# A change to a kernel

A Trainium2 kernel in raw Bass. Each change is traced through the code before it is run; then its result is given, and at the end why.

## The inputs

From the reference program:

~~~python
D_MODEL = 1024
BATCH = 1
SEQ = 256
DEPTH = 1
DEC_BATCH = 8
DEC_SEQ = 4
PAST_LEN = 2048
PAGE_SIZE = 128
H_A = 4
DK_A = 128
DV_A = 128
D_A = H_A * DK_A
DV_TOT_A = H_A * DV_A
HGRN_CHUNK = 64
H_B = 8
HD_B = 64
D_B = H_B * HD_B
LORA_W = 64
LORA_A = 64
LORA_G = 128
RW_START = 2 * D_A + 2 * DV_TOT_A
RW_COLS = 3 * D_B + LORA_W + LORA_A + LORA_G
GATE_START = RW_START + RW_COLS
D_IN = GATE_START + 2 * D_MODEL
N_EXPERTS = 32
TOP_K = 4
D_FF = 1024
SWIGLU_LIMIT = 7.0
SWIGLU_ALPHA = 1.702
MOE_BLOCK = 128
EPS = 1e-6
RWKV_GN_EPS = 64e-5
kernel_name = "hgrn2_rwkv7_gated_moe_decode_step"
_drawn_inputs = setup_inputs
def setup_inputs(seed: int = 0) -> dict:
    key = jax.random.key(seed)
    ks = jax.random.split(key, 32)
    def nrm(k, shape, scale):
        return jax.random.normal(k, shape, jnp.float32) * scale
    return {
        "x_prompt": nrm(ks[0], (BATCH, SEQ, D_MODEL), 1.0),
        "x_sample": nrm(ks[1], (DEC_BATCH, DEC_SEQ, D_MODEL), 1.0),
        "state_hgrn": nrm(ks[2], (DEPTH, DEC_BATCH, H_A, DK_A, DV_A), 0.5),
        "state_rwkv": nrm(ks[3], (DEPTH, DEC_BATCH, H_B, HD_B, HD_B), 0.3),
        "state_shift": nrm(ks[4], (DEPTH, DEC_BATCH, D_MODEL), 1.0),
        "norm1_w": 1.0 + nrm(ks[5], (DEPTH, D_MODEL), 0.02),
        "w_in": nrm(ks[6], (DEPTH, D_MODEL, D_IN), D_MODEL ** -0.5),
        "hgrn_lb_logits": nrm(ks[7], (DEPTH + 1, D_A), 0.5),
        "hgrn_gnorm_w": 1.0 + nrm(ks[8], (DEPTH, DV_A), 0.02),
        "rwkv_mu": jax.random.uniform(ks[9], (DEPTH, RW_COLS), jnp.float32),
        "rwkv_w0": nrm(ks[10], (DEPTH, D_B), 0.5),
        "rwkv_w2": nrm(ks[11], (DEPTH, LORA_W, D_B), 0.5 * LORA_W ** -0.5),
        "rwkv_a0": nrm(ks[12], (DEPTH, D_B), 0.1),
        "rwkv_a2": nrm(ks[13], (DEPTH, LORA_A, D_B), 0.5 * LORA_A ** -0.5),
        "rwkv_g2": nrm(ks[14], (DEPTH, LORA_G, D_B), LORA_G ** -0.5),
        "rwkv_k_k": 0.85 + nrm(ks[15], (DEPTH, D_B), 0.02),
        "rwkv_k_a": 1.0 + nrm(ks[16], (DEPTH, D_B), 0.02),
        "rwkv_r_k": nrm(ks[17], (DEPTH, H_B, HD_B), 0.1),
        "rwkv_ln_w": 1.0 + nrm(ks[18], (DEPTH, D_B), 0.02),
        "rwkv_ln_b": nrm(ks[19], (DEPTH, D_B), 0.02),
        "w_branch_a": nrm(ks[20], (DEPTH, DV_TOT_A, D_MODEL), DV_TOT_A ** -0.5),
        "w_branch_b": nrm(ks[21], (DEPTH, D_B, D_MODEL), D_B ** -0.5),
        "w_out": nrm(ks[22], (DEPTH, D_MODEL, D_MODEL), D_MODEL ** -0.5),
        "norm2_w": 1.0 + nrm(ks[23], (DEPTH, D_MODEL), 0.02),
        "router_w": nrm(ks[24], (DEPTH, D_MODEL, N_EXPERTS), D_MODEL ** -0.5),
        "router_b": nrm(ks[25], (DEPTH, N_EXPERTS), 0.01),
        "expert_w_gu": nrm(ks[26], (DEPTH, N_EXPERTS, D_MODEL, 2 * D_FF), D_MODEL ** -0.5),
        "expert_b_gu": nrm(ks[27], (DEPTH, N_EXPERTS, 2 * D_FF), 0.01),
        "expert_w_down": nrm(ks[28], (DEPTH, N_EXPERTS, D_FF, D_MODEL), D_FF ** -0.5),
        "expert_b_down": nrm(ks[29], (DEPTH, N_EXPERTS, D_MODEL), 0.01),
        "final_norm_w": 1.0 + nrm(ks[30], (D_MODEL,), 0.02),
    }
def setup_inputs(seed=0):
    import zlib
    import numpy as np
    out = dict(_drawn_inputs(seed))
    spreads = {}
    factors = {'rwkv_k_k': 3.53, 'expert_b_gu': 8.0, 'expert_b_down': 8.0, 'final_norm_w': 2.764}
    for name, (base, spread) in spreads.items():
        noise = np.random.default_rng([zlib.crc32(name.encode()), seed]).standard_normal(out[name].shape)
        drawn = base * np.exp(spread * noise) if base else spread * noise
        out[name] = __import__('jax').numpy.asarray(drawn.astype(out[name].dtype))
    for name, factor in factors.items():
        out[name] = (out[name] * factor).astype(out[name].dtype)
    return out
~~~

## The kernel

This version passes the check below. Parts that the changes do not touch are left out, as marked.

~~~python
from contextlib import ExitStack
import concourse.bass as bass
from concourse import mybir
P = 128
F32 = mybir.dt.float32
I32 = mybir.dt.int32
BF16 = mybir.dt.bfloat16
U32 = mybir.dt.uint32
ALU = mybir.AluOpType
ACT = mybir.ActivationFunctionType
AX = mybir.AxisListType
D = 1024
KT = D // P
NP_, NS = 256, 32
NB, TS = 8, 4
NT = NP_ + NS
NX = NT + NB
TILES = [(0, 128), (128, 128), (256, 32)]
# ... lines 19 to 23 left out
FM = 4 * NT
NE, TOPK = 32, 4
# ... lines 26 to 28 left out
LIMIT, ALPHA = 7.0, 1.702
W_SCALE = -0.6065306597126334
SLOTS = 64
# ... lines 32 to 35 left out
TW = 7
# ... lines 37 to 44 left out
def bcast(ap, shape):
    return ap.to_broadcast(shape)
def layer_kernel(nc, x_prompt, x_sample, state_hgrn, state_rwkv, state_shift, norm1_w, w_in, hgrn_lb_logits,
# ... lines 48 to 52 left out
    with ctx:
# ... lines 54 to 66 left out
        before = take(128)
        ones = take(128)
        rb_bc = take(32)
# ... lines 70 to 92 left out
        fm = [take(FM) for _ in range(12)]
# ... lines 94 to 125 left out
        bank = [ctx.enter_context(nc.psum_tensor(f"bank{i}", [P, 512], F32)) for i in range(8)]
# ... lines 127 to 137 left out
        ramp = ones64
# ... lines 139 to 145 left out
        xr = tm[:, 0:3 * D].rearrange("p (t d) -> p t d", t=3)
        x2 = tm[:, 3 * D:6 * D].rearrange("p (t d) -> p t d", t=3)
        res2 = fm[0][:, 0:D]
        x2T = arena[:, off3 + 5 * FM:off3 + 7 * FM]
# ... lines 150 to 154 left out
        lg, v8, i8f, gk = rtake(96), rtake(24), rtake(24), rtake(12)
        gsum, Mk, M, Rk = rtake(6), rtake(384), rtake(96), rtake(96)
        dst_e, off_e, dest, Ck = rtake(96), rtake(NE), rtake(12), rtake(NE)
        nov, ovend, ramp64, btf = rtake(NE), rtake(NE), rtake(64), rtake(64)
        wte, pmod = rtake(96), rtake(1)
# ... lines 160 to 166 stand in the diff
        braw = arena[:, off3 + 10 * FM:off3 + 10 * FM + 2 * DFF]
        bdn = fm[9][0:NE, 0:D]
        bgu3 = tm[:, CH:CH + DFF].bitcast(BF16)
# ... lines 170 to 177 left out
        def S(name):
            if name not in names:
                names[name] = sem(name)
            return names[name]
        counts = {}
        def done(ins, name):
            ins.then_inc(S(name), 1)
            counts[name] = counts.get(name, 0) + 1
            return counts[name]
        def done_wait(eng, ins, name):
            eng.wait_ge(S(name), done(ins, name))
# ... lines 189 to 195 left out
        ba, bb, wo = (w.rearrange("(k p) c -> p k c", p=P) for w in (w_branch_a[0], w_branch_b[0], w_out[0]))
        def mix_chunk(n):
            s = (n + 3) % RING_MIX if n < N_IN + 6 else n - (N_IN + 6) + RING_MIX
            slot = ring[:, s * CH:(s + 1) * CH]
            if n < N_IN:
                return slot.rearrange("p (k c) -> p k c", k=KT), v_in[:, :, starts[n]:starts[n] + CPC]
            n -= N_IN
            src, k0 = [(ba, 0), (ba, 2), (bb, 0), (bb, 2), (wo, 0), (wo, 2), (wo, 4), (wo, 6)][n]
            return slot.rearrange("p (k c) -> p k c", k=2), src[:, k0:k0 + 2, :]
# ... lines 205 to 212 left out
        def pe_w_wait(quad, s):
            nc.tensor.wait_ge(w_loaded[s % WS], quad * (16 * QUAD * ECH // WS) + 16 * (s // WS + 1))
        def acc(t):
# ... lines 216 to 221 stand in the diff
            for name, n in sizes.items():
                out[name] = at_
# ... lines 224 to 227 left out
        smp_dve = step_counts(ins=1, mask=2, z=6, uexp=2, y=2, new=4)
# ... lines 229 to 233 left out
        def _(sp):
            sp.dma_start(norm_bc[0:1, :], norm1_w).then_inc(S("norm_loaded"), 16)
            for t, (o, n) in enumerate(TILES):
                src = x_prompt[0, o:o + n, :] if t < 2 else x_sample.rearrange("b t d -> (b t) d")
                sp.dma_start(xs[0:n, t, :], src).then_inc(S(f"x_loaded{t}"), 16)
            sp.dma_start(xn[NS:NS + NB, 2, :], state_shift[0]).then_inc(S("shift_loaded"), 16)
            for n in list(range(N_IN + 4)) + [N_IN + 6, N_IN + 7, N_IN + 4, N_IN + 5]:
                if n == N_IN + 6:
                    sp.wait_ge(S("oa_done"), 3)
                    for t, (o, rows) in enumerate(TILES):
                        src = x_prompt[0, o:o + rows, :] if t < 2 else x_sample.rearrange("b t d -> (b t) d")
                        sp.dma_start(xr[0:rows, t, :], src).then_inc(S("xr_loaded"), 16)
                    sp.dma_start(norm_bc, norm2_w.partition_broadcast(P)).then_inc(S("norm_loaded"), 16)
                    sp.wait_ge(S("rws_out"), 16 * NB)
                if n >= RING_MIX and n < N_IN + 6:
                    m = n - RING_MIX
                    if m < N_IN:
                        sp.wait_ge(S("pj_done"), pj_after(m))
                    else:
                        sp.wait_ge(S("branch"), 8)
                if n == 1:
                    sp.wait_ge(S("par_loaded"), 16 * 11)
                dst, src = mix_chunk(n)
                sp.dma_start(dst, src).then_inc(ring_loaded[n % RING_MIX] if n < N_IN + 6 else wo_loaded[n - N_IN - 6], 16)
            sp.wait_ge(S("merged"), 8)
            for x in (0, 2, 3):
                sp.dma_start(braw[NE * x:NE * x + NE, :], expert_b_gu[0]).then_inc(S("braw_loaded"), 16)
            sp.dma_start(bdn, expert_b_down[0]).then_inc(S("bdn_loaded"), 16)
            sp.wait_ge(S("rwp_out"), 16)
            for s in (0, 1, 2, 3, 5):
# ... lines 264 to 270 stand in the diff
            sp.dma_start(norm_bc, final_norm_w.partition_broadcast(P)).then_inc(S("norm_loaded"), 16)
            for s in range(WS, QUAD * ECH):
                sp.wait_ge(w_used, s - WS + 1)
                w_load(sp, s // ECH, s)
            sp.wait_ge(S("blocks"), 1)
            with sp.Fori(1, sp.value_load(nblk[0:1, 1:2], min_val=NE // QUAD, max_val=BLOCKS // QUAD)) as quad:
                for j in range(QUAD):
                    e = sp.value_load(bt[0:1, bass.ds(quad * QUAD + j, 1)], min_val=0, max_val=NE - 1)
                    for s in range(j * ECH, (j + 1) * ECH):
                        sp.wait_ge(w_used, quad * (QUAD * ECH) + (s - WS + 1))
                        w_load(sp, e, s)
            for t, (o, rows) in enumerate(TILES):
                sp.wait_ge(S("xn_done"), 6 + t + 1)
                dst = y_prompt[0, o:o + rows, :] if t < 2 else y_sample.rearrange("b t d -> (b t) d")
                sp.dma_start(dst, xr[0:rows, t, :]).then_inc(S("y_out"), 16)
            sp.wait_ge(S("shift_out"), 32)
            sp.wait_ge(S("hgrn_out"), 32)
            sp.wait_ge(S("rws_out"), 16 * NB)
            sp.wait_ge(S("rwp_out"), 16)
            sp.wait_ge(S("y_out"), 48)
        @block.tensor
        def _(pe):
# ... lines 293 to 303 left out
            for t, (o, n) in enumerate(TILES):
                pe.wait_ge(S("xn_done"), t + 1)
# ... lines 306 to 403 left out
            def smp_scores():
                pe.wait_ge(S("smp_dve"), smp_dve["ins"] + 1)
# ... lines 406 to 428 left out
            def smp_solve():
                for G in range(2):
# ... lines 431 to 433 left out
                    mm(bank[4 + G][:, 0:64], PMs[:, G * 512 + 256:G * 512 + 384], stk[:, G * 192:G * 192 + 64], start=True, stop=False,
                       skip_group_check=True)
# ... lines 436 to 449 left out
                for G in range(2):
                    pe.wait_ge(S("smp_dve"), smp_dve["z"] + 4 + G + 1)
                    for hh in range(4):
# ... lines 453 to 455 left out
                        i = mm(out, stk[o, G * 192:G * 192 + 64], PMs[o, c + 3 * P:c + 3 * P + NS], start=False, stop=(G == 1),
                               skip_group_check=True)
# ... lines 458 to 486 left out
            def hgrn_prompt(t, i3):
# ... lines 488 to 517 left out
                for c in range(4):
# ... lines 519 to 522 left out
                    for h in range(HA):
                        i = mm(bank[2][C * c:C * c + C, h * P:(h + 1) * P], f4(qt, h, o + C * c, C),
                               sH[:, (g % 5) * 512 + h * P:(g % 5) * 512 + (h + 1) * P], start=False, stop=True,
                               skip_group_check=True)
                done(i, "hg_o")
            def hgrn_sample():
# ... lines 529 to 542 left out
                for b in range(NB):
                    for h in range(HA):
                        i = mm(bank[4][NS * h:NS * h + NS, 0:P], qm[:, h * NT + NS * b:h * NT + NS * b + NS],
                               s0h[:, (b * HA + h) * P:(b * HA + h + 1) * P], start=False, stop=(b == NB - 1),
                               skip_group_check=True)
# ... lines 548 to 567 left out
            for u in range(4):
# ... lines 569 to 595 left out
                for lev in range(4):
# ... lines 597 to 600 left out
                    src, dst = (PQ[:, 0:1024], PQ[:, 1024:2048])[::1 if lev % 2 else -1]
# ... lines 602 to 639 left out
                for hh in range(4):
                    out = bank[2][64 * (hh % 2):64 * (hh % 2) + 64, (hh // 2) * P:(hh // 2 + 1) * P]
                    h = 4 * G + hh
                    mm(out, wta[:, hh * P:hh * P + 64], PM[:, hh * 512 + P:hh * 512 + 256], start=(hh < 2), stop=False,
                       skip_group_check=True)
# ... lines 645 to 659 left out
                for c in range(4):
# ... lines 661 to 664 left out
                    for hh in range(4):
                        s, hp = 64 * (hh % 2), hh // 2
                        q = 2 * G + hp
                        i = mm(bank[4 + c][s:s + 64, P + hp * 64:P + (hp + 1) * 64],
                               phi[s:s + 64, c * P + hp * 64:c * P + (hp + 1) * 64],
                               s_all[s:s + 64, g * 256 + q * 64:g * 256 + (q + 1) * 64], start=False, stop=True,
                               skip_group_check=True)
                    done(i, "rw_chain")
                    for hh in range(4):
                        s, hp = 64 * (hh % 2), hh // 2
                        q = 2 * G + hp
                        i = mm(bank[2][s:s + 64, hp * P + C * c:hp * P + C * c + C],
                               s_all[s:s + 64, g * 256 + q * 64:g * 256 + (q + 1) * 64],
                               Rh[s:s + 64, hp * P + C * c:hp * P + C * c + C], start=False, stop=True,
                               skip_group_check=True)
# ... lines 680 to 697 left out
            for br in range(2):
# ... lines 699 to 704 left out
                for j in range(KT):
# ... lines 706 to 708 left out
                    for kt in range(4):
                        slot, _ = mix_chunk(N_IN + 2 * br + kt // 2)
                        i = mm(bank[n % 2][:, 0:NT], slot[:, kt % 2, j * P:(j + 1) * P],
                               (obT if br else oaT)[:, kt * NT:(kt + 1) * NT], start=(kt == 0), stop=(kt == 3))
# ... lines 713 to 716 left out
            pe.wait_ge(S("xr_loaded"), 48)
            pe.wait_ge(S("rwp_end"), 1)
# ... lines 719 to 742 stand in the diff
                    if k % 4 == 3 and (t < 2 or k == 7):
# ... lines 744 to 773 stand in the diff
                    i = mm(bank[6][0:rows, t * NE:(t + 1) * NE], (before if s == t else ones)[0:n, 0:rows],
                           M[0:n, s * NE:(s + 1) * NE], start=(s == 0), stop=(s == t))
# ... lines 776 to 782 stand in the diff
                        i = mm(bank[6][64 * h:64 * h + 64, :], sel[0:rows, t * SLOTS:(t + 1) * SLOTS],
                               x2[0:rows, t, h * 512:(h + 1) * 512], start=(t == 0), stop=(t == 2), skip_group_check=True)
                i.then_inc(S("picked"), 1)
# ... lines 786 to 792 left out
            def dn_lhs(j, r):
                return actT[:, r * P + SLOTS * j:r * P + SLOTS * (j + 1)]
# ... lines 795 to 821 stand in the diff
                    pe.wait_ge(S("rows_evac"), i * 2 + x + 1)
                    if x == 1:
                        for t, (o, rows) in enumerate(TILES):
                            ins = nc.tensor.transpose(bank[6][:, o:o + rows], gsel[0:rows, t * P:(t + 1) * P], ident[0:rows, 0:rows])
                        ins.then_inc(S("gt_T"), 1)
                    for c in range(KT):
                        if c % 2 == 0:
                            pe_w_wait(quad, s0 + c // 2)
                        w = w_slots[(s0 + c // 2) % WS][:, (c % 2) * CH:(c % 2 + 1) * CH]
                        if c == 6:
                            if x == 0:
                                pe.wait_ge(S("gsel_ready"), i + 1)
                            for q in (0, 2, 1, 3):
                                mm(bank[q % 2][64 * (q // 2):64 * (q // 2) + 64, :], ind[:, x * SLOTS:(x + 1) * SLOTS],
                                   bgu3[:, q * 512:(q + 1) * 512], start=False, stop=False, skip_group_check=True)
                        for q in (0, 2, 1, 3):
                            if c == 0 and q == 1:
                                pe.wait_ge(S("y_evac"), i * 4 + 2 * x + 2)
                            ins = mm(bank[q % 2][64 * (q // 2):64 * (q // 2) + 64, :], gu_lhs(c),
                                     w[:, q * 512:(q + 1) * 512], start=(c == 0), stop=(c == KT - 1), skip_group_check=True)
                        if c % 2 == 1:
                            ins.then_inc(w_used, 1)
                    pe.wait_ge(S("sel_ready"), i * 2 + x + 2)
# ... lines 845 to 852 stand in the diff
                    pe.wait_ge(S("act_ready"), i * 2 + x + 1)
                    for q in range(4):
                        ins = nc.tensor.transpose(bank[0][:, q * P:(q + 1) * P], act_s[:, q * P:(q + 1) * P], ident)
                    ins.then_inc(S("actT"), 1)
                    if x == 1:
                        pe.wait_ge(S("xg_evac"), i * 2 + 3)
                        pick_T()
                    pe.wait_ge(S("actT_evac"), i * 2 + x + 1)
                    for j in range(DN):
                        pe_w_wait(quad, s0 + GU + j)
                        w = w_slots[(s0 + GU + j) % WS]
                        for r in range(4):
                            for h in range(2):
                                ins = mm(bank[1][64 * h:64 * h + 64, :], dn_lhs(j, r), w[:, r * D + h * 512:r * D + (h + 1) * 512],
# ... lines 867 to 873 stand in the diff
                for p in range(2):
                    pe_pair(quad, p)
            pe.wait_ge(S("y_evac"), quads * 8 + 2)
            for t in range(3):
                done(add(t), "wo_done")
        @block.scalar
        def _(act):
            def fn(out, in_, f, **kw):
                return nc.scalar.activation(out, in_, f, **kw)
# ... lines 883 to 891 left out
            xv = xnT.rearrange("p (k t) -> p k t", k=KT)
            for t, (o, n) in enumerate(TILES):
# ... lines 894 to 898 left out
            for e in range(5):
                act.wait_ge(S("xT_done"), e + 1)
                t, k0 = e // 2, 4 * (e % 2)
# ... lines 902 to 906 left out
            act.wait_ge(S("xn_done"), 3)
# ... lines 908 to 944 left out
            def evac_ig(k):
                act.wait_ge(S("pj_done"), k + 1)
                if k < 30:
                    dst, m = (hiT, hgT)[(k - 22) // 4], (k - 22) % 4
# ... lines 949 to 1081 left out
            for u in range(4):
# ... lines 1083 to 1090 left out
                for lev in range(4):
                    act.wait_ge(S("rw_sq"), 4 * u + lev + 1)
                    d0 = 1024 * ((lev + 1) % 2 == 0)
                    for x in range(2):
                        src, dst = bank[4 + x][:, :], PQ[:, d0 + 512 * x:d0 + 512 * (x + 1)]
                        if lev == 3:
                            src, dst = (v.rearrange("p (h c) -> p h c", h=2)[:, :, P:2 * P] for v in (src, dst))
                        i = fn(dst, src, ACT.Copy)
# ... lines 1099 to 1106 left out
                done(fn(wta, bank[6][:, :], ACT.Copy), "rw_WT_evac")
# ... lines 1108 to 1113 left out
            done_wait(act, fn(PM[0:64, 0:512], bank[4][0:64, :], ACT.Copy), "rwp_end")
            act.dma_start(rwkv_p[0, 0].rearrange("h v k -> v h k"), PM[0:64, 0:512].rearrange("p (h k) -> p h k", h=HB))\
               .then_inc(S("rwp_out"), 16)
            for t, (o, rows) in enumerate(TILES):
                act.wait_ge(S("gated_T"), t + 1)
                done(fn(oaT.rearrange("p (q t) -> p q t", q=4)[:, :, o:o + rows],
# ... lines 1120 to 1129 stand in the diff
                        i = fn(res2[r, c], out, ACT.Copy)
                    done_wait(act, i, "act_step")
                    for h in range(2):
                        i = fn(sq2[r, h * 512:(h + 1) * 512], res2[r, h * 512:(h + 1) * 512], ACT.Square, accum_out=st3[r, 4 + h:5 + h])
                done_wait(act, i, "act_step")
                done_wait(act, fn(st3[r, 6 + t:7 + t], st3[r, 2 * t:2 * t + 1], ACT.Identity, bias=st3[r, 2 * t + 1:2 * t + 2]), "act_step")
                done_wait(act, fn(st3[r, 9 + t:10 + t], st3[r, 6 + t:7 + t], ACT.Ln, scale=1.0 / D, bias=epsc[r, 0:1]), "act_step")
                done(fn(st3[r, 12 + t:13 + t], st3[r, 9 + t:10 + t], ACT.Exp, scale=-0.5), "rstd")
# ... lines 1138 to 1165 stand in the diff
            nc.scalar.preload_act_table_set("sigmoid_and_others")
            def act_pair(i):
                for x in range(2):
                    if x == 1:
                        act.wait_ge(S("gt_T"), i + 1)
                        act.wait_ge(S("added"), i + 1)
                        fn(GT, bank[6][:, 0:NT], ACT.Copy).then_inc(S("gt_evac"), 1)
                    act.wait_ge(S("glu_ready"), i * 2 + x + 1)
                    fn(sig, glu, ACT.Sigmoid, scale=ALPHA).then_inc(S("sig_ready"), 1)
                    act.wait_ge(S("picked"), i * 2 + x + 2)
                    fn(xg4, picked4, ACT.Copy).then_inc(S("xg_evac"), 1)
                    def rows_T():
                        act.wait_ge(S("picked_T"), i * 2 + x + 2)
                        fn(xT, bank[6][:, :], ACT.Copy).then_inc(S("rows_evac"), 1)
# ... lines 1180 to 1182 left out
                    fn(actT, bank[0][:, :], ACT.Copy).then_inc(S("actT_evac"), 1)
# ... lines 1184 to 1186 left out
                    fn(yo[64 * x:64 * x + 64, 0:512], bank[1][0:64, :], ACT.Copy).then_inc(S("y_evac"), 1)
            act_pair(0)
            with act.Fori(1, act.value_load(nblk[0:1, 0:1], min_val=NE // 2, max_val=BLOCKS // 2)) as i:
# ... lines 1190 to 1197 stand in the diff
            def step(ins, name="dve_step"):
                done_wait(dve, ins, name)
            def pc(a, c):
# ... lines 1201 to 1204 left out
            for t, (o, n) in enumerate(TILES):
                dve.wait_ge(S("rstd"), t + 1)
                for h in range(2):
                    c = slice(h * 512, (h + 1) * 512)
                    i = v.scalar_tensor_tensor(out=xn[0:n, t, c], in0=xs[0:n, t, c], scalar=stat[0:n, 8 + t:9 + t],
                                               in1=bank[6 + h][0:n, :], op0=ALU.mult, op1=ALU.mult)
                step(i, "xn_done")
# ... lines 1212 to 1218 left out
            step(v.reciprocal(stat[:, 28:32], stat[:, 24:28]))
            step(v.tensor_tensor(lb, stat[:, 16:20], stat[:, 28:32], ALU.mult))
            step(v.tensor_tensor(omlb, stat[:, 20:24], stat[:, 28:32], ALU.mult))
            for k in range(14):
# ... lines 1223 to 1226 left out
                dst = quarter(fm[k // 4], k % 4) if k < 12 else (waT, glT)[k - 12]
# ... lines 1228 to 1295 left out
            for s, (n, mid) in enumerate(((C, C // 2 - 1), (TS, TS // 2 - 1))):
                src, dst = chunks(fm[9])[s], chunks(fm[3])[s]
# ... lines 1298 to 1427 left out
            for u in range(4):
# ... lines 1429 to 1460 left out
                for c in range(4):
# ... lines 1462 to 1464 left out
                    step(v.tensor_tensor(s_all[:, a:a + P].rearrange("p (q v) -> p q v", q=2),
                                         bank[4 + c][:, P:2 * P].rearrange("p (q v) -> p q v", q=2),
                                         bcast(gr[:, 2 * G:2 * G + 2, g:g + 1], [P, 2, 64]), ALU.mult), "rw_state")
# ... lines 1468 to 1470 left out
            for n in range(16):
                dve.wait_ge(S("branch"), n + 1)
                dve.wait_ge(S("sgate"), n // 4 + 1)
                dst, sg = mT[:, (n % 8) * NT:(n % 8 + 1) * NT], quarter(gate[n // 4], n % 4)
                if n < 8:
                    step(v.tensor_tensor(dst, bank[n % 2][:, 0:NT], sg, ALU.mult), "br_evac")
                    if n == 3:
                        ob_final(4)
                else:
                    step(v.tensor_tensor(btmp, bank[n % 2][:, 0:NT], sg, ALU.mult), "br_evac")
                    step(v.tensor_tensor(dst, dst, btmp, ALU.add), "merged")
            def onehot(out, c0, w, slots, weights=None):
                for t, (o, rows) in enumerate(TILES):
                    dst, src, s1 = out[0:rows, t * w + c0:t * w + c0 + SLOTS], ramp[0:rows, 0:SLOTS], slots[0:rows, t:t + 1]
                    if weights is None:
                        i = v.tensor_scalar(dst, src, s1, None, ALU.is_equal)
                    else:
# ... lines 1488 to 1529 stand in the diff
            step(v.tensor_copy(Ck, bank[6][:, 96:128]))
            R0, M0 = (a.rearrange("p (t e) -> p t e", t=3)[:, :, 0] for a in (Rk, M))
            step(v.scalar_tensor_tensor(out=selc, in0=R0, scalar=1.0, in1=M0, op0=ALU.add, op1=ALU.mult))
# ... lines 1533 to 1538 stand in the diff
            step(v.tensor_tensor_scan(ovend, ones[:, 0:NE], nov, 0.0, ALU.mult, ALU.add))
            le3, j3 = le.rearrange("p (j e) -> p j e", e=NE), [P, TABS - NE, NE]
            v.tensor_copy(btf[:, 0:NE], ramp[:, 0:NE])
            v.tensor_scalar(Ck[0:1, 0:OVER], ramp[0:1, 0:OVER], float(QUAD), ovend[0:1, NE - 1:NE], ALU.mult, ALU.is_lt)
            step(v.tensor_tensor(le3, bcast(ovend.unsqueeze(1), j3), bcast(ramp[:, 0:TABS - NE].unsqueeze(2), j3), ALU.is_le))
            step(v.tensor_reduce(btf[:, NE:TABS], le3, AX.X, ALU.add))
            v.tensor_reduce(gsum[0:1, 1:2], Ck[0:1, 0:OVER], AX.X, ALU.add)
            step(v.tensor_scalar(btf[:, 0:TABS], btf[:, 0:TABS], float(NE - 1), None, ALU.min))
            v.tensor_copy(bt[0:1, 0:TABS], btf[0:1, 0:TABS])
            v.tensor_scalar(nblk[0:1, 0:1], gsum[0:1, 1:2], float(QUAD // 2), float(NE // 2), ALU.mult, ALU.add)
            step(v.tensor_scalar(nblk[0:1, 1:2], gsum[0:1, 1:2], float(NE // QUAD), None, ALU.add), "blocks")
# ... lines 1550 to 1554 left out
            step(v.scalar_tensor_tensor(out=d3, in0=r3, scalar=float(SLOTS), in1=bcast(off_e.unsqueeze(1), e3),
                                        op0=ALU.is_ge, op1=ALU.mult))
            step(v.tensor_tensor(d3, d3, r3, ALU.add))
            step(v.tensor_tensor(d3, d3, bcast(ramp64[:, 0:NE].unsqueeze(1), e3), ALU.add))
            step(v.tensor_tensor(M4, M4, bcast(d3.unsqueeze(2), k4), ALU.mult))
            step(v.tensor_reduce(dest.rearrange("p (t k) -> p t k", t=3), M4, AX.X, ALU.add))
# ... lines 1561 to 1578 left out
            def dve_pair(i):
                v.tensor_copy(gselc, tab[:, bass.ds(i * (2 * TW), 2 * TW)]).then_inc(S("loop_step"), 1)
                dve.wait_ge(S("loop_step"), i * LOOP_STEPS + 1)
                for x in range(2):
                    v.tensor_scalar(ind[:, x * SLOTS:(x + 1) * SLOTS], ones[:, 0:SLOTS],
                                    gselc[:, x * TW + 6:x * TW + 7], None, ALU.mult)
                    ins = onehot(gsel, x * SLOTS, P, gselc[:, x * TW:x * TW + 3], gselc[:, x * TW + 3:x * TW + 6])
                ins.then_inc(S("gsel_ready"), 1)
                dve.wait_ge(S("gsel_ready"), i + 1)
                for x in range(2):
                    dve.wait_ge(S("picked"), i * 2 + x + 1)
                    v.tensor_copy(selc, tab[:, bass.ds(i * (2 * TW) + TW * (x + 1), 3)]).then_inc(S("loop_step"), 1)
                    dve.wait_ge(S("loop_step"), i * LOOP_STEPS + 3 * x + 2)
                    onehot(sel, 0, SLOTS, selc).then_inc(S("sel_ready"), 1)
                    dve.wait_ge(S("sel_ready"), i * 2 + x + 2)
                    dve.wait_ge(w_used, i * (2 * ECH) + (ECH * x + GU))
                    for b in range(2):
                        ins = v.tensor_scalar(by_row(glu, b), gu_half(b, 0), LIMIT, None, ALU.min)
                    ins.then_inc(S("glu_ready"), 1)
                    for b in range(2):
                        ins = v.tensor_scalar(by_row(lin, b), gu_half(b, 1), LIMIT, -LIMIT, ALU.min, ALU.max)
                    ins.then_inc(S("loop_step"), 1)
# ... lines 1601 to 1606 left out
                    v.tensor_copy(yo[64 * x:64 * x + 64, 512:1024], bank[1][64:128, :]).then_inc(S("y_evac"), 1)
                    dve.wait_ge(S("act_ready"), i * 2 + x + 1)
            dve_pair(0)
# ... lines 1610 to 1616 stand in the diff
            def step(ins, name="pool_step"):
                done_wait(pool, ins, name)
            step(g.memset(epsc[:, 0:1], EPS), "eps")
# ... lines 1620 to 1626 left out
            pool.dma_start(rb_bc, router_b.partition_broadcast(P)).then_inc(S("const_loaded"), 16)
# ... lines 1628 to 1675 left out
            for b in range(NB):
                dst, src = smp_state(S_s, state_rwkv, b)
                pool.dma_start(dst, src).then_inc(S("s0_loaded"), 16)
# ... lines 1679 to 1694 left out
            for b in range(NB):
                src, dst = smp_state(S0T, rwkv_s, b)
                pool.dma_start(dst, src).then_inc(S("rws_out"), 16)
            pool.wait_ge(S("rw_end"), 1)
            pool.dma_start(rw_sb.rearrange("p (k e) -> p k e", k=KT), router_w[0].rearrange("(k p) e -> p k e", p=P))\
# ... lines 1700 to 1703 left out
            step(g.tensor_copy(ramp, ramp_i))
            pool.wait_ge(S("rw_end"), 1)
            step(g.memset(lg, 0.0))
# ... lines 1707 to 1710 left out
            step(g.tensor_scalar(ramp64, ramp[:, 0:64], float(SLOTS), None, ALU.mult), "ramp")
            pool.wait_ge(S("braw_loaded"), 48)
            pool.wait_ge(S("wo_done"), 1)
            step(g.memset(bgu3[32:64, :], 0.0))
            step(g.tensor_copy(bgu3[0:32, :], braw[0:32, :]))
            step(g.tensor_copy(bgu3[64:128, :], braw[64:128, :]))
            for r in (slice(64, 128), slice(96, 128)):
# ... lines 1718 to 1724 stand in the diff
_INS = ("x_prompt", "x_sample", "state_hgrn", "state_rwkv", "state_shift", "norm1_w", "w_in", "hgrn_lb_logits", "hgrn_gnorm_w",
        "rwkv_mu", "rwkv_w0", "rwkv_w2", "rwkv_a0", "rwkv_a2", "rwkv_g2", "rwkv_k_k", "rwkv_k_a", "rwkv_r_k", "rwkv_ln_w",
# ... lines 1727 to 1730 left out
def kernel(**inputs):
# ... lines 1732 to 1741 left out
    for i, shape in enumerate(_OUTS):
# ... lines 1743 to 1746 left out
~~~

## The check

Each version is built for the chip and then run in the instruction-level simulator with its race detector on. The run must end, and the outputs must be finite and agree with the reference within bounds. A version can fail by a data race, a semaphore race, a deadlock, NaN or inf, wrong values, a read of memory that it has not written, or a refusal by the build. The simulator fills memory that was never written with NaN and refuses most reads of bytes that still belong to an earlier tile.

## Change 1, to the kernel above

~~~diff
--- before.py
+++ after.py
@@ -160,7 +160,7 @@
         qk, inb, sk = (rtake(3 * TABS * TOPK) for _ in range(3))
         le = arena[:, rt[0] - 9 * TABS * TOPK:rt[0] - 9 * TABS * TOPK + (TABS - NE) * NE]
         rw_sb = rtake(KT * NE)
-        wT = fm[1][0:NE, 0:NT]
+        wT = fm[7][0:NE, 512 + NT:512 + 2 * NT]
         bt = ctx.enter_context(nc.sbuf_tensor("block_table", [1, 64], I32))
         nblk = ctx.enter_context(nc.sbuf_tensor("block_count", [1, 2], I32))
         i8 = ctx.enter_context(nc.sbuf_tensor("expert_index", [P, 24], U32))
@@ -216,6 +216,9 @@
             if t < 2:
                 return [(bank[2 + 2 * t + h][:, :], slice(h * 512, (h + 1) * 512)) for h in range(2)]
             return [(bank[7][NS * h:NS * h + NS, 0:256], slice(h * 256, (h + 1) * 256)) for h in range(4)]
+        X2_ORDER = (2, 0, 1)
+        def logit_cols(t):
+            return bank[0][:, 0:NE] if t == 1 else bank[6][:, 256 + t * NE:256 + (t + 1) * NE]
         block = ctx.enter_context(nc.Block())
         def step_counts(**sizes):
             at_, out = 0, {}
@@ -264,7 +267,7 @@
                 w_load(sp, 0, s)
             sp.wait_ge(S("wo_done"), 1)
             w_load(sp, 0, 4)
-            sp.wait_ge(S("wo_done"), 3)
+            sp.wait_ge(S("wo_done"), 4)
             for s in (6, 7):
                 w_load(sp, 1, s)
             sp.wait_ge(S("xn_done"), 6)
@@ -719,24 +722,21 @@
             for t, (o, rows) in enumerate(TILES):
                 for out, c in acc(t):
                     mm(out, ident[0:rows, 0:rows], xr[0:rows, t, c], start=True, stop=False, skip_group_check=True)
-            def w_out_tile(t, k0, k1):
+            def w_out_tile(t, parts):
                 o, rows = TILES[t]
-                for kt in range(k0, k1):
-                    if t == 0 and kt % 2 == 0:
+                for kt in range(KT):
+                    if t == 2 and kt % 2 == 0:
                         chunk_ready(N_IN + 4 + kt // 2)
                     slot, _ = mix_chunk(N_IN + 4 + kt // 2)
-                    if t == 0:
+                    if t == 2:
                         pe.wait_ge(S("merged"), kt + 1)
-                    for out, c in acc(t):
+                    for out, c in parts:
                         i = mm(out, mT[:, kt * NT + o:kt * NT + o + rows], slot[:, kt % 2, c], start=False, stop=True,
                                skip_group_check=True)
-                if k1 == KT:
-                    done(i, "wo_done")
-            def x2_T(t):
+                done(i, "wo_done")
+            def x2_T(n, t):
                 rows = TILES[t][1]
-                pe.wait_ge(S("xn_done"), 3 + t + 1)
-                if t == 1:
-                    pe.wait_ge(S("x2T_evac"), 2)
+                pe.wait_ge(S("xn_done"), 3 + n + 1)
                 for k in range(KT):
                     b, c = (bank[k // 4], (k % 4) * P) if t < 2 else (bank[6], k * NS)
                     i = nc.tensor.transpose(b[:, c:c + rows], x2[0:rows, t, k * P:(k + 1) * P], ident[0:rows, 0:rows])
@@ -744,30 +744,32 @@
                         done(i, "x2T")
             def logits(t):
                 o, rows = TILES[t]
+                out = logit_cols(t)
                 for kt in range(KT):
-                    i = mm(bank[0][0:rows, t * NE:(t + 1) * NE], x2T[:, kt * NT + o:kt * NT + o + rows],
-                           rw_sb[:, kt * NE:(kt + 1) * NE], start=(kt == 0), stop=(kt == KT - 1))
-                return i
+                    i = mm(out[0:rows, :], x2T[:, kt * NT + o:kt * NT + o + rows], rw_sb[:, kt * NE:(kt + 1) * NE],
+                           start=(kt == 0), stop=(kt == KT - 1))
+                done(i, "logits")
             def keep_busy(n):
                 for _ in range(n):
                     mm(bank[1][:, 0:P], ident, ones, start=True, stop=True)
-            w_out_tile(0, 0, KT)
-            w_out_tile(1, 0, KT)
-            x2_T(0)
-            w_out_tile(2, 0, 6)
-            x2_T(1)
-            w_out_tile(2, 6, KT)
+            w_out_tile(2, acc(2))
+            w_out_tile(0, acc(0))
+            w_out_tile(1, acc(1)[0:1])
+            x2_T(0, 2)
+            x2_T(1, 0)
+            w_out_tile(1, acc(1)[1:2])
             pe.wait_ge(S("router_loaded"), 16)
-            pe.wait_ge(S("x2T_evac"), 4)
+            pe.wait_ge(S("x2T_evac"), 1)
+            logits(2)
+            pe.wait_ge(S("x2T_evac"), 3)
             logits(0)
+            keep_busy(2)
+            x2_T(2, 1)
+            keep_busy(4)
+            pe.wait_ge(S("x2T_evac"), 5)
             logits(1)
             keep_busy(8)
-            x2_T(2)
-            keep_busy(4)
-            pe.wait_ge(S("x2T_evac"), 5)
-            done(logits(2), "logits")
-            keep_busy(14)
-            pe.wait_ge(S("chosen"), 1)
+            pe.wait_ge(S("chosen"), 3)
             for t, (o, rows) in enumerate(TILES):
                 for s in range(t + 1):
                     n = TILES[s][1]
@@ -776,7 +778,7 @@
             for s, (o, n) in enumerate(TILES):
                 i = mm(bank[6][:, 3 * NE:4 * NE], ones[0:n, :], M[0:n, s * NE:(s + 1) * NE], start=(s == 0), stop=(s == 2))
             done(i, "ranks")
-            keep_busy(6)
+            keep_busy(8)
             def pick():
                 for t, (o, rows) in enumerate(TILES):
                     for h in range(2):
@@ -795,27 +797,24 @@
             def b_down(t):
                 o, rows = TILES[t]
                 for out, c in acc(t):
-                    mm(out, wT[:, o:o + rows], bdn[:, c], start=False, stop=True, skip_group_check=True)
+                    i = mm(out, wT[:, o:o + rows], bdn[:, c], start=False, stop=True, skip_group_check=True)
+                return i
             def add(t):
                 o, rows = TILES[t]
                 for out, c in acc(t):
                     i = mm(out, GT[:, o:o + rows], yo[:, c], start=False, stop=True, skip_group_check=True)
                 return i
+            pe.wait_ge(S("sel_ready"), 1)
+            pick()
             pe.wait_ge(S("weights_ready"), 1)
             for t, (o, rows) in enumerate(TILES):
                 i = nc.tensor.transpose(bank[0][0:NE, o:o + rows], wte[0:rows, t * NE:(t + 1) * NE], ident[0:rows, 0:rows])
             done(i, "wT")
-            pe.wait_ge(S("sel_ready"), 1)
-            pick()
-            pe.wait_ge(S("bdn_loaded"), 16)
-            pe.wait_ge(S("wT_evac"), 1)
-            b_down(0)
             pe.wait_ge(S("xg_evac"), 1)
             pick_T()
-            b_down(1)
-            b_down(2)
             pe.wait_ge(S("bgu3"), 1)
-            def pe_pair(quad, p):
+            pe.wait_ge(S("wT_evac"), 1)
+            def pe_pair(quad, p, first=False):
                 i = quad * 2 + p
                 for x in range(2):
                     s0 = (2 * p + x) * ECH
@@ -845,8 +844,10 @@
                     pe.wait_ge(S("gt_evac"), i + 1 + x)
                     pick()
                     if x == 0:
+                        if first:
+                            pe.wait_ge(S("bdn_loaded"), 16)
                         for t in range(3):
-                            ins = add(t)
+                            ins = b_down(t) if first else add(t)
                         ins.then_inc(S("added"), 1)
                         pe.wait_ge(S("xg_evac"), i * 2 + 2)
                         pick_T()
@@ -867,7 +868,7 @@
                                          start=(j == 0 and r == 0), stop=(j == DN - 1 and r == 3), skip_group_check=True)
                         ins.then_inc(w_used, 1)
             for p in range(2):
-                pe_pair(0, p)
+                pe_pair(0, p, p == 0)
             pe.wait_ge(S("blocks"), 1)
             quads = pe.value_load(nblk[0:1, 1:2], min_val=NE // QUAD, max_val=BLOCKS // QUAD)
             with pe.Fori(1, quads) as quad:
@@ -1120,10 +1121,12 @@
                         bank[5 + t].rearrange("p (q t) -> p q t", q=4)[:, :, 0:rows], ACT.Copy), "gated_T_evac")
             ob_square(4)
             ob_rstd(4)
-            def residual_norm(t):
+            def residual_norm(t, wo):
                 r = slice(0, TILES[t][1])
+                act.wait_ge(S("wo_done"), wo[0])
                 if t < 2:
                     for h, (out, c) in enumerate(acc(t)):
+                        act.wait_ge(S("wo_done"), wo[h])
                         i = fn(sq2[r, c], out, ACT.Square, accum_out=st3[r, 2 * t + h:2 * t + h + 1])
                 else:
                     for out, c in acc(t):
@@ -1138,28 +1141,26 @@
             x2v = x2T.rearrange("p (k t) -> p k t", k=KT)
             def x2_evac(t):
                 for k0 in (0, 4) if t < 2 else (0,):
-                    act.wait_ge(S("x2T"), 2 * t + k0 // 4 + 1)
+                    act.wait_ge(S("x2T"), (2, 4, 1)[t] + k0 // 4)
                     if t < 2:
                         i = fn(x2v[:, k0:k0 + 4, 128 * t:128 * t + 128], bank[k0 // 4].rearrange("p (k t) -> p k t", k=4), ACT.Copy)
                     else:
                         i = fn(x2v[:, :, NP_:NT], bank[6][:, 0:KT * NS].rearrange("p (k t) -> p k t", k=KT), ACT.Copy)
                     done(i, "x2T_evac")
-            for t in range(3):
-                if t == 2:
-                    x2_evac(1)
-                act.wait_ge(S("wo_done"), t + 1)
-                residual_norm(t)
-                if t == 1:
-                    x2_evac(0)
+            residual_norm(2, (1,))
+            residual_norm(0, (2, 2))
             x2_evac(2)
+            x2_evac(0)
+            residual_norm(1, (3, 4))
+            x2_evac(1)
             act.wait_ge(S("gk_in"), 1)
             done(fn(gk, gk, ACT.Exp), "gk_exp")
             xg4 = xg.rearrange("p (j s q) -> p j s q", j=2, s=2)
             picked4 = bank[6].rearrange("p (j q s) -> p j s q", j=2, s=2)
+            act.wait_ge(S("picked"), 1)
+            fn(xg4, picked4, ACT.Copy).then_inc(S("xg_evac"), 1)
             act.wait_ge(S("wT"), 1)
             fn(wT, bank[0][0:NE, 0:NT], ACT.Copy).then_inc(S("wT_evac"), 1)
-            act.wait_ge(S("picked"), 1)
-            fn(xg4, picked4, ACT.Copy).then_inc(S("xg_evac"), 1)
             act.wait_ge(S("picked_T"), 1)
             fn(xT, bank[6][:, :], ACT.Copy).then_inc(S("rows_evac"), 1)
             act.wait_ge(S("blocks"), 1)
@@ -1190,8 +1191,7 @@
                 act_pair(i)
             nc.scalar.preload_act_table_set("natural_log_exp_and_others")
             for t in range(3):
-                act.wait_ge(S("wo_done"), 3 + t + 1)
-                residual_norm(t)
+                residual_norm(t, (4 + t + 1, 4 + t + 1))
         @block.vector
         def _(dve):
             v = nc.vector
@@ -1488,42 +1488,32 @@
                         i = v.tensor_scalar(dst, src, s1, weights[0:rows, t:t + 1], ALU.is_equal, ALU.mult)
                 return i
             dve.wait_ge(S("norm_loaded"), 32)
-            def norm_rows(n, dst):
-                for t, (o, rows) in enumerate(TILES):
-                    dve.wait_ge(S("rstd"), 3 * n + t + 1)
+            def norm_rows(n, dst, order):
+                for x, t in enumerate(order):
+                    rows = TILES[t][1]
+                    dve.wait_ge(S("rstd"), 3 * n + x + 1)
                     for out, c in acc(t) if t < 2 else [(res2[0:rows, 0:512], slice(0, 512)), (res2[0:rows, 512:D], slice(512, D))]:
                         i = v.scalar_tensor_tensor(out=dst[0:rows, t, c], in0=out, scalar=st3[0:rows, 12 + t:13 + t],
                                                    in1=norm_bc[0:rows, c], op0=ALU.mult, op1=ALU.mult)
                     step(i, "xn_done")
-            norm_rows(1, x2)
+            norm_rows(1, x2, X2_ORDER)
             dve.wait_ge(S("ramp"), 1)
-            dve.wait_ge(S("logits"), 1)
-            v.tensor_tensor(lg[0:NS, 64:96], bank[0][0:NS, 64:96], rb_bc[0:NS, :], ALU.add)
-            step(v.tensor_tensor(lg[:, 0:64].rearrange("p (t e) -> p t e", t=2), bank[0][:, 0:64].rearrange("p (t e) -> p t e", t=2),
-                                 bcast(rb_bc.unsqueeze(1), [P, 2, NE]), ALU.add))
-            for t in range(3):
-                i = v.max(v8[:, 8 * t:8 * t + 8], lg[:, NE * t:NE * (t + 1)])
-            step(i)
-            for t in range(3):
-                i = v.max_index(i8[:, 8 * t:8 * t + 8], v8[:, 8 * t:8 * t + 8], lg[:, NE * t:NE * (t + 1)])
-            step(i)
-            step(v.tensor_copy(i8f, i8[:, :]))
             top = i8f.rearrange("p (t j) -> p t j", t=3)[:, :, 0:TOPK]
             vals = v8.rearrange("p (t j) -> p t j", t=3)
             M4 = Mk.rearrange("p (t k e) -> p t k e", t=3, k=TOPK)
             k4 = [P, 3, TOPK, NE]
-            step(v.tensor_tensor(M4, bcast(top.unsqueeze(3), k4), bcast(ramp[:, 0:NE].unsqueeze(1).unsqueeze(1), k4), ALU.is_equal))
-            step(v.tensor_reduce(M.rearrange("p (t e) -> p t e", t=3), Mk.rearrange("p (t k e) -> p t e k", t=3, k=TOPK), AX.X, ALU.add),
-                 "chosen")
+            for x, t in enumerate(X2_ORDER):
+                rows, e8 = TILES[t][1], slice(8 * t, 8 * t + 8)
+                dve.wait_ge(S("logits"), x + 1)
+                step(v.tensor_tensor(lg[0:rows, t * NE:(t + 1) * NE], logit_cols(t)[0:rows, :], rb_bc[0:rows, :], ALU.add))
+                step(v.max(v8[:, e8], lg[:, NE * t:NE * (t + 1)]))
+                step(v.max_index(i8[:, e8], v8[:, e8], lg[:, NE * t:NE * (t + 1)]))
+                step(v.tensor_copy(i8f[:, e8], i8[:, e8]))
+                step(v.tensor_tensor(M4[:, t], bcast(top[:, t].unsqueeze(2), k4[0:1] + k4[2:4]), bcast(ramp[:, 0:NE].unsqueeze(1), k4[0:1] + k4[2:4]),
+                                     ALU.is_equal))
+                step(v.tensor_reduce(M[:, t * NE:(t + 1) * NE], M4[:, t].rearrange("p k e -> p e k"), AX.X, ALU.add), "chosen")
             gk3 = gk.rearrange("p (t k) -> p t k", t=3)
             step(v.tensor_tensor(gk3, vals[:, :, 0:TOPK], bcast(vals[:, :, 0:1], [P, 3, TOPK]), ALU.subtract), "gk_in")
-            dve.wait_ge(S("gk_exp"), 1)
-            step(v.tensor_reduce(gsum[:, 0:3], gk3, AX.X, ALU.add))
-            step(v.reciprocal(gsum[:, 3:6], gsum[:, 0:3]))
-            step(v.tensor_tensor(gk3, gk3, bcast(gsum[:, 3:6].unsqueeze(2), [P, 3, TOPK]), ALU.mult))
-            W4 = sk[:, 0:3 * TOPK * NE].rearrange("p (t k e) -> p t k e", t=3, k=TOPK)
-            step(v.tensor_tensor(W4, M4, bcast(gk3.unsqueeze(3), k4), ALU.mult))
-            step(v.tensor_reduce(wte.rearrange("p (t e) -> p t e", t=3), W4.rearrange("p t k e -> p t e k"), AX.X, ALU.add), "weights_ready")
             dve.wait_ge(S("ranks"), 1)
             v.tensor_copy(Rk[:, 0:64], bank[6][:, 0:64])
             v.tensor_copy(Rk[0:NS, 64:96], bank[6][0:NS, 64:96])
@@ -1533,6 +1523,13 @@
             step(v.tensor_scalar(selc, selc, -1.0, None, ALU.add))
             dve.wait_ge(S("bgu3"), 1)
             step(onehot(sel, 0, SLOTS, selc), "sel_ready")
+            dve.wait_ge(S("gk_exp"), 1)
+            step(v.tensor_reduce(gsum[:, 0:3], gk3, AX.X, ALU.add))
+            step(v.reciprocal(gsum[:, 3:6], gsum[:, 0:3]))
+            step(v.tensor_tensor(gk3, gk3, bcast(gsum[:, 3:6].unsqueeze(2), [P, 3, TOPK]), ALU.mult))
+            W4 = sk[:, 0:3 * TOPK * NE].rearrange("p (t k e) -> p t k e", t=3, k=TOPK)
+            step(v.tensor_tensor(W4, M4, bcast(gk3.unsqueeze(3), k4), ALU.mult))
+            step(v.tensor_reduce(wte.rearrange("p (t e) -> p t e", t=3), W4.rearrange("p t k e -> p t e k"), AX.X, ALU.add), "weights_ready")
             step(v.tensor_scalar(nov, Ck, float(SLOTS), None, ALU.is_gt))
             for j in range(2, (NT - 1) // SLOTS + 1):
                 step(v.scalar_tensor_tensor(out=nov, in0=Ck, scalar=float(SLOTS * j), in1=nov, op0=ALU.is_gt, op1=ALU.add))
@@ -1610,7 +1607,7 @@
             with dve.Fori(1, dve.value_load(nblk[0:1, 0:1], min_val=NE // 2, max_val=BLOCKS // 2)) as i:
                 dve_pair(i)
             dve.wait_ge(S("norm_loaded"), 48)
-            norm_rows(2, xr)
+            norm_rows(2, xr, (0, 1, 2))
         @block.gpsimd
         def _(pool):
             g = nc.gpsimd
@@ -1718,7 +1715,7 @@
                 step(g.tensor_tensor(braw[r, :], braw[r, :], bgu3[r, :], ALU.subtract))
                 i = g.tensor_copy(bgu3[r, :], braw[r, :])
                 step(i, "bgu3" if r.start == 96 else "pool_step")
-            pool.wait_ge(S("logits"), 1)
+            pool.wait_ge(S("logits"), 3)
             g.memset(GT, 0.0).then_inc(S("gt_evac"), 1)
             for x in range(2):
                 g.memset(yo[:, x * 512:(x + 1) * 512], 0.0).then_inc(S("y_evac"), 1)
~~~

### Trace

1. Hunks, in order.
 - `wT` moves from `fm[1]` to `fm[7]`, columns 800 to 1088 (NT = 288).
 - New `X2_ORDER = (2, 0, 1)` and `logit_cols`: bank 0 columns 0:32 for tile 1, bank 6 columns 256:288 for tile 0, 320:352 for tile 2.
 - SP waits `wo_done` 4 instead of 3 before slots 6 and 7.
 - PE: `w_out_tile` takes parts, `x2_T` takes an ordinal, and `logits` counts per tile; the call order is rewritten.
 - PE: `chosen` is awaited at 3. `pick` moves ahead of the `wT` transposes. `b_down` moves into the first `pe_pair`, with `bdn_loaded`.
 - ACT: `residual_norm` takes wait values, the evacuations are reordered, and `picked` precedes `wT`. The final norms wait for 5, 6, 7.
 - DVE: the norm order is 2, 0, 1, top-k runs per tile, and the weights follow `sel_ready`.
 - Pool waits `logits` 3 before clearing `GT`.

2. Does the moved `wT` fit? A row of `fm` is FM = 4 * 288 = 1152 elements, and 512 + 576 = 1088 stays inside. `x2T` spans off3 + 5 FM to off3 + 7 FM. With `bdn` in `fm[9]` and `braw` from 10 FM, none of these overlaps row 7 in the printed layout. Other tenants of `fm[7]` are in omitted lines. The writer before use is the ACT copy that counts `wT_evac`; PE waits for it before `pe_pair`, so `b_down` reads written bytes.

3. `wo_done` counts. Calls: tile 2 gives 1, tile 0 gives 2, the first half of tile 1 gives 3, the second half 4; the final adds give 5, 6, 7. ACT waits (1,), then (2, 2), then 3 and 4 by half, later 4 + t + 1. For tile 2, `wo[0]` alone is used. SP's wait for 4 covers the last reader of the mixing slots. These agree.

4. Can the new order stall? PE completes `wo_done` 1, 2, 3, then `x2_T(0, 2)` waits for `xn_done` 4. That needs `rstd` 4, hence only `wo_done` 1. `x2_T(1, 0)` waits for 5, which needs `wo_done` 2. ACT's third norm waits for 3 then 4, and PE issues the second half of tile 1 without needing that norm. `x2_T(2, 1)` waits for `xn_done` 6, available afterwards. No cycle.

5. `x2T` counts. `done(i, "x2T")` fires when `k % 4 == 3 and (t < 2 or k == 7)`. Tile 2 gives 1; tile 0 gives 2 at k = 3 and 3 at k = 7; tile 1 gives 4 and 5. ACT waits for `(2, 4, 1)[t] + k0 // 4`: tile 2 for 1, tile 0 for 2 and 3, tile 1 for 4 and 5. Evacuation counts are 1, then 2 and 3, then 4 and 5. PE's waits at 1, 3 and 5 before the three `logits` calls match, so the counts themselves are sound.

6. Which banks are live between them? `logits(0)` follows `x2T_evac` 3, so tile 0's transposes in banks 0 and 1 have been read. `keep_busy(2)` writes `bank[1][:, 0:P]`; bank 1 is free then, and this closes by the wait for 3.

7. Next comes `x2_T(2, 1)`. For tile 1 the target is `(bank[k // 4], (k % 4) * P)`. k = 0..3 fill bank 0 columns 0, 128, 256, 384; k = 4..7 fill bank 1 at the same columns. So k = 4 lies in `bank[1][:, 0:128]`. The following line is `keep_busy(4)`, whose body is `mm(bank[1][:, 0:P], ident, ones, start=True, stop=True)`. Is there a wait between? `keep_busy` holds none, and `pe.wait_ge(S("x2T_evac"), 5)` stands after the call, not before it.

8. The reader: ACT's `x2_evac(1)` with k0 = 4 waits for `x2T` 5, raised by the k = 7 transpose, then copies all of bank 1 into `x2v[:, 4:8, 128:256]`. The four filler matmuls are next on PE after that same transpose and wait for nothing. The increment orders ACT after the transposes but not against the filler. PE's writes to `bank[1][:, 0:128]` and ACT's read of it are therefore unordered, on the same bytes. The Trainium skill (PSUM) says that TensorE writing a bank and quadrant that ScalarE is reading is a collision. In the old order, `keep_busy(4)` followed `x2_T(2)`, which used bank 6, so the filler was harmless.

9. Could the bytes also be wrong? In PE order the filler lands after the k = 4 transpose, and `ident` times `ones` gives ones. Chunk 4 of tile 1 would then be ones if ACT reads late, spoiling tile 1's logits. The missing order is the first fault; the values are a consequence.

10. Per-tile logits in bank 6: after `logits` 1, DVE adds `logit_cols(2)[0:32]`, reading bank 6 columns 320:352. PE then needs only `x2T_evac` 3 before `logits(0)` writes bank 6 columns 256:288 on all partitions. No DVE semaphore is awaited, so quadrant 0 of bank 6 can be read and written at once. Columns differ, but the rule is by bank and quadrant. Timing may separate them; nothing printed orders them. `logits(1)` uses bank 0, away from both.

11. Do the `ranks` matmuls disturb a late logit read in bank 6? PE waits for `chosen` 3, raised after DVE's last tile, so this closes.

12. `pick` and `wT`: DVE raises `sel_ready` before the weights, and PE picks first. ACT copies `xg` then `wT`; PE raises `wT` before waiting for `xg_evac` 1. No cycle. Bank 0 was last read by DVE for tile 1's logits, ahead of `chosen` 3, so the transposes are ordered.

13. `b_down` in the first pair replaces `add(0..2)`, whose first call read zeroed `yo`. `p == 0` alone selects it, and `added` still counts once. Pool's `GT` clear waits for the third `logits`, after the last `mT` read. Both close.

14. Weighing: the filler after `x2_T(2, 1)` overwrites bytes that ACT still has to read, and no schedule supplies the missing wait. Step 10's bank overlap is the same class. Wrong values would come behind. The race detector is expected to report bank 1, or possibly bank 6 before it.

Verdict before the run: it fails with a data race (chance of passing: 3 in 100).

### Result

The version failed with a data race.

~~~text
PsumBankConflict: PSUM bank conflict (core 0): DVE READ(bank6) and the earlier PE WRITE(bank6) both use PSUM bank 6, partitions 0-31, and nothing orders them: the earlier instruction is PE instruction #1617 and engine DVE is only synchronized with PE instructions through #1609.
Prior Instruction I-2384 :  PE Matmult out=[dt.float32@bank6_set+256:[[512, 128], [1, 32]]] in=[dt.float32@arena_set+11735:[[28400, 128], [1, 32]], dt.float32@arena_set+13840:[[28400, 128], [1, 128]]] start_tensor_calc=False stop_tensor_calc=True tile_size=(128, 128) tile_position=(0, 0)  update:S[logits]++1
Current Instruction I-4705 : DVE TensorTensor wait:S[logits]>=1 out=[dt.float32@arena_set+8432:[[28400, 32], [1, 32]]] in=[dt.float32@bank6_set+320:[[512, 32], [1, 32]], dt.float32@arena_set+512:[[28400, 32], [1, 32]]] op=AluOpType.add  update:S[dve_step]++1
~~~

## Trying a fix

Step 10 found it: DVE #I-4705 reads `bank6_set+320` after `logits` 1, synchronized through #1609, while `logits(0)` up to #1617 writes `bank6_set+256`. PE can take a signal from the add itself; `chosen` comes later. Steps 7 and 8 name the second fault, the bank 1 filler, cured by swapping.

~~~diff
--- before.py
+++ after.py
@@ -763,9 +763,10 @@
             logits(2)
             pe.wait_ge(S("x2T_evac"), 3)
+            pe.wait_ge(S("lg_read"), 1)
             logits(0)
             keep_busy(2)
             x2_T(2, 1)
+            pe.wait_ge(S("x2T_evac"), 5)
             keep_busy(4)
-            pe.wait_ge(S("x2T_evac"), 5)
             logits(1)
             keep_busy(8)
@@ -1506,5 +1507,5 @@
                 rows, e8 = TILES[t][1], slice(8 * t, 8 * t + 8)
                 dve.wait_ge(S("logits"), x + 1)
-                step(v.tensor_tensor(lg[0:rows, t * NE:(t + 1) * NE], logit_cols(t)[0:rows, :], rb_bc[0:rows, :], ALU.add))
+                step(v.tensor_tensor(lg[0:rows, t * NE:(t + 1) * NE], logit_cols(t)[0:rows, :], rb_bc[0:rows, :], ALU.add), "lg_read")
                 step(v.max(v8[:, e8], lg[:, NE * t:NE * (t + 1)]))
                 step(v.max_index(i8[:, e8], v8[:, e8], lg[:, NE * t:NE * (t + 1)]))
~~~

`lg_read` 1 orders tile 2's read before PE writes bank 6 again, and the filler now follows `x2T_evac` 5. No cycle appears: DVE's earlier norm of tile 1 needs `wo_done` 4, raised before `logits(2)`. The add leaves the `dve_step` count, which left-out lines might use by number. The chief risk is another tenant of `fm[7]` under the moved `wT`, hidden so far; a pass is more likely than not. Chance of passing: 77 in 100.

The patched version passed the check.

The run confirms that the patched version passes; it was not run on a chip. The patch cures the reported fault: the add that reads bank 6 now precedes `logits(0)`. Given up are `logits(0)` running ahead of that add, which follows tile 1's norm on DVE, and the filler during the wait for `x2T_evac` 5. No run tested the swapped `keep_busy(4)` alone, so that hunk rests on the code; the risk seen in `fm[7]` did not show.

## Why change 1 failed

The rule is in the message and in the Trainium skill (PSUM): two engines must not be in one bank and quadrant at once, even in different columns. Overlap in time is a real collision, with error status and likely wrong reads; so the failing kernel could also go wrong on a chip (not run). In the old code one `logits` signal came after all tiles, so DVE never read between them. The rule also covers the filler in bank 1.

The trace in hindsight. Step 10 holds the reported pair; the trace put it second. Step 9's "The missing order is the first fault", said of bank 1, holds against the wrong values it is compared with, but the checker stopped first on bank 6. Step 14 favours bank 1 too, though it allows "possibly bank 6 before it". Steps 7 and 8 describe a fault in the code that no run reported; the patched version no longer has it. Step 10's doubt, "Timing may separate them", is settled: the checker judges by ordering, not by timing. Step 2 leaves other tenants of `fm[7]` to left-out lines; the passing run found no conflict there. The counts in steps 3 and 5 recompute correctly.

To carry over. When one completion signal is split into one per tile, check for each early reader whether a later write of the producer goes to the same PSUM bank and quadrant, even in other columns, with nothing that orders the read before it. When calls are reordered around filler matmuls, check which bank the filler writes and whether other engines' reads of that bank and quadrant are ordered before it.
